# A change to a kernel

A Trainium2 kernel in Tile. Each change is traced through the code before it is run; then its result is given, and at the end why.

## The inputs

From the reference program:

~~~python
D_MODEL = 1024
BATCH = 1
SEQ = 4096
DEPTH = 1
DEC_BATCH = 8
DEC_SEQ = 8
PAST_LEN = 4096
PAGE_SIZE = 128
HEAD_DIM = 64
ATTN_HEADS = D_MODEL // 128
KV_HEADS = max(1, ATTN_HEADS // 4)
Q_PER_KV = ATTN_HEADS // KV_HEADS
ATTN_DIM = ATTN_HEADS * HEAD_DIM
KV_DIM = KV_HEADS * HEAD_DIM
WINDOW = 128
ATTN_BLOCK = WINDOW
MEM_HEADS = 4
MEM_DIM = MEM_HEADS * HEAD_DIM
N_MEM = 256
CONV_DIM = D_MODEL - ATTN_DIM - MEM_DIM
CONV_W = 3
CONV_BUF = CONV_W - 1
MIX_DIM = CONV_DIM + ATTN_DIM + MEM_DIM
IN_DIM = 4 * CONV_DIM + 2 * ATTN_DIM + 2 * KV_DIM + 2 * MEM_DIM
RMS_EPS = 1e-6
kernel_name = "hymba_conv_swa_sink_memxattn_step"
_drawn_inputs = setup_inputs
def setup_inputs(seed: int = 0) -> dict:
    key = jax.random.key(seed)
    ks = jax.random.split(key, 20)
    f32 = jnp.float32
    nrm = lambda k, shp, sc: jax.random.normal(k, shp, f32) * sc
    return {
        "x_prompt": nrm(ks[0], (BATCH, SEQ, D_MODEL), 1.0),
        "x_sample": nrm(ks[1], (DEC_BATCH, DEC_SEQ, D_MODEL), 1.0),
        "mem_prompt": nrm(ks[2], (BATCH, N_MEM, D_MODEL), 1.0),
        "cache_win_k": nrm(ks[3], (DEPTH, DEC_BATCH, WINDOW, KV_HEADS, HEAD_DIM), 1.0),
        "cache_win_v": nrm(ks[4], (DEPTH, DEC_BATCH, WINDOW, KV_HEADS, HEAD_DIM), 1.0),
        "state_conv": nrm(ks[5], (DEPTH, DEC_BATCH, CONV_BUF, CONV_DIM), 1.0),
        "cache_mem_k": nrm(ks[6], (DEPTH, DEC_BATCH, N_MEM, MEM_HEADS, HEAD_DIM), 1.0),
        "cache_mem_v": nrm(ks[7], (DEPTH, DEC_BATCH, N_MEM, MEM_HEADS, HEAD_DIM), 1.0),
        "norm_pre": 1.0 + nrm(ks[8], (DEPTH, D_MODEL), 0.05),
        "norm_post": 1.0 + nrm(ks[9], (DEPTH, D_MODEL), 0.05),
        "norm_mem": 1.0 + nrm(ks[10], (DEPTH, D_MODEL), 0.05),
        "w_in": nrm(ks[11], (DEPTH, D_MODEL, IN_DIM), D_MODEL ** -0.5),
        "conv_w": nrm(ks[12], (DEPTH, CONV_W, CONV_DIM), CONV_W ** -0.5),
        "attn_sinks": nrm(ks[13], (DEPTH, ATTN_HEADS), 0.5),
        "w_mem_kv": nrm(ks[14], (DEPTH, D_MODEL, 2 * MEM_DIM), D_MODEL ** -0.5),
        "w_out": nrm(ks[15], (DEPTH, MIX_DIM, D_MODEL), MIX_DIM ** -0.5),
    }
def setup_inputs(seed=0):
    import zlib
    import numpy as np
    out = dict(_drawn_inputs(seed))
    spreads = {}
    factors = {'attn_sinks': 8.0}
    for name, (base, spread) in spreads.items():
        noise = np.random.default_rng([zlib.crc32(name.encode()), seed]).standard_normal(out[name].shape)
        drawn = base * np.exp(spread * noise) if base else spread * noise
        out[name] = jnp.asarray(drawn.astype(out[name].dtype))
    for name, factor in factors.items():
        out[name] = (out[name] * factor).astype(out[name].dtype)
    return out
~~~

## The kernel

This version passes the check below. Parts that the changes do not touch are left out, as marked.

~~~python
from contextlib import ExitStack
import concourse.bass as bass
import concourse.tile as tile
from concourse import mybir
from concourse.masks import make_identity
from concourse._compat import with_exitstack
F32 = mybir.dt.float32
F32R = mybir.dt.float32r
U8 = mybir.dt.uint8
AF = mybir.ActivationFunctionType
ALU = mybir.AluOpType
AX = mybir.AxisListType
P = 128
D = 1024
KT = D // P
KH = KT // 2
HD = 64
NS = 64
NB = 8
NT = 4096 + NS
HW = 260
XR = 320
NBLK = NT // (2 * HW)
CT = 256
NCH = 4096 // CT
# ... lines 26 to 32 left out
def f(ap):
    return ap.bitcast(F32)
@with_exitstack
def hybrid_layer(ctx: ExitStack, tc: tile.TileContext, a: dict):
    nc = tc.nc
    TE, V, S, G, DMA = nc.tensor, nc.vector, nc.scalar, nc.gpsimd, nc.sync
    const = ctx.enter_context(tc.tile_pool(name="const", bufs=1))
    tiny = ctx.enter_context(tc.tile_pool(name="tiny", bufs=3))
# ... lines 41 to 64 left out
    hxp = pa.enter_context(tc.tile_pool(name="hx", bufs=4))
# ... lines 66 to 69 left out
    def z_pool(where, name, w=2):
        return where.enter_context(tc.tile_pool(name=name, bufs=1))
    def open_phase(ph):
# ... lines 73 to 82 left out
        else:
            tp = [own.enter_context(tc.tile_pool(name=f"t2{n}", bufs=3)) for n in "ab"]
            z = [z_pool(own, n) for n in ("z8", "z9", "y0", "y1", "z10", "y2")]
            zp[2], zp[1] = [z[0], z[1], z[4]], [z[2], z[3], z[5]]
        if ph < 2:
            tp = own.enter_context(tc.tile_pool(name=f"t{ph}", bufs=(7, 9)[ph]))
# ... lines 89 to 112 left out
        for fn in late:
# ... lines 114 to 131 left out
        copy = S.copy(w[:, 0], raw)
# ... lines 133 to 137 left out
        raw = temp(f"wr{ph}_{qi}{o}")[:, :512]
# ... lines 139 to 228 left out
        for half in range(2):
# ... lines 230 to 253 left out
        in_turn(V.tensor_tensor(x, x, rb.unsqueeze(1).to_broadcast([P, KH, HW]), op=ALU.mult))
# ... lines 255 to 273 left out
        V.tensor_tensor(lo, src, f(hi), op=ALU.subtract)
        return hi, lo
    def product(w, h, bank, first=True, last=True):
# ... lines 277 to 285 left out
        add = lambda dst, other: V.tensor_tensor(dst, c, other, op=ALU.add)
# ... lines 287 to 314 left out
        V.tensor_tensor(lo, z, f(hi), op=ALU.subtract)
# ... lines 316 to 326 left out
        S.activation(th, z, AF.Tanh, scale=0.5)
        V.scalar_tensor_tensor(th, th, 1.0, z, op0=ALU.add, op1=ALU.mult)
# ... lines 329 to 337 left out
        S.activation(th, zg, AF.Tanh, scale=0.5)
        V.scalar_tensor_tensor(zg, th, 1.0, zg, op0=ALU.add, op1=ALU.mult)
# ... lines 340 to 344 left out
        V.scalar_tensor_tensor(zg, zb, 0.5, zg, op0=ALU.mult, op1=ALU.mult)
# ... lines 346 to 375 left out
    def finish(ph, b, zz, second):
        jobs = []
        for qi, pair in enumerate(PHASES[ph]):
            z, ct = zz[qi // 2][second][:, qi % 2], pair[second]
            if ct < 8:
                if not second and qi % 2:
                    jobs.append(lambda z=z, c=ct // 4: finish_conv_gate(b, c, z))
                elif second and qi % 2:
                    z1, z2 = zz[qi // 2]
                    zq = z1[:, 0], z2[:, 0], z1[:, 1], z2[:, 1]
                    jobs.append(lambda zq=zq, c=ct // 4: finish_conv(b, c, *zq))
            elif ct == 13:
                jobs.append(lambda z=z: finish_v(b, z))
            elif ct in (8, 9, 14, 15, 16, 17):
                idx = ct - 6 if ct < 12 else ct - 10
                jobs.append(lambda z=z, idx=idx: finish_gate(b, z, idx))
            else:
                idx = 0 if ct == 12 else ct - 9 if ct < 12 else ct - 15
                jobs.append(lambda z=z, idx=idx: finish_parts(b, z, idx, second))
        return jobs
# ... lines 396 to 431 left out
        nph, nb = (ph, b + 1) if b + 1 < NBLK else (ph + 1, 0)
# ... lines 433 to 469 left out
    def first_fill(o, q, raw=None):
# ... lines 471 to 501 left out
        sums = lambda q, k: [lambda: first_sums(q, k)]
# ... lines 503 to 534 left out
        for nb, o in {(0, 1): [(0, "B12")], (0, 2): [(0, "B22")], (0, 3): [(1, "B11")], (0, 4): [(1, "B21")],
                      (0, 6): [(1, "B12")], (0, 7): [(1, "B22")], (1, 2): [(2, "B11")], (1, 3): [(2, "B21")],
                      (1, 4): [(2, "B12")], (1, 5): [(2, "B22")]}.get((b, s), ()):
            x_of(0, nb, o)
        row_queue()
    def plain_block(b):
        banks, zz[b] = {}, [[None, None], [None, None]]
        for s, (wo_, ho, tag) in enumerate(PLAIN):
# ... lines 543 to 545 left out
            row, half = 1 - s % 2, s // 4
# ... lines 547 to 560 left out
    in_order.enter_context(tc.manual_schedule(engines={mybir.EngineType.PE, mybir.EngineType.DVE, mybir.EngineType.SP,
                                                       mybir.EngineType.Activation, mybir.EngineType.Pool}))
    x_of(0, 0, "B11", 2)
    first_w("A21")
    S.mul(tiny.tile([P, 8], F32, tag="mx", name="table"), mhalf, 1.0)
# ... lines 566 to 568 left out
    for _ in range(9):
# ... lines 570 to 587 left out
    third = {}
    def third_start():
# ... lines 590 to 602 left out
        third["pre"] = right.enter_context(tc.tile_pool(name="pre", bufs=1, side="right"))
        parts = [third["pre"].tile([P, 12, P], F32, tag="q", name=f"mparts{i}", bufs=2) for i in range(2)]
# ... lines 605 to 613 left out
        third[k] = xm, wm
# ... lines 615 to 620 left out
        tc.keep_in_program_order(S.activation(t, t, AF.Square, accum_out=mss[:, i : i + 1]))
# ... lines 622 to 636 left out
        V.tensor_tensor(wl, wm, f(wh), op=ALU.subtract)
# ... lines 638 to 647 left out
        third["keys"] = third["mem"].tile([P, 512], F32, tag="wm", name="mkeys").rearrange("p (m n) -> p m n", m=2)
# ... lines 649 to 652 left out
    def mem_keys():
        mk, keys = third["mk"], third["keys"]
# ... lines 655 to 658 left out
        for hh in range(2):
            src = t[hh * 64 : hh * 64 + 64].rearrange("p j m k -> p j (m k)")
# ... lines 661 to 665 left out
    def third_jobs(b, p):
        n = NP_ * (b - 1) + p
        jobs = []
        at = {4 * k // 3: k for k in range(KT)}
# ... lines 670 to 690 left out
    def first_chunk():
        mem_stack.close()
        third["work"] = mem_stack.enter_context(tc.tile_pool(name="work", bufs=5, side="right"))
# ... lines 694 to 700 left out
        for left, right_, both in chunk.pairs():
# ... lines 702 to 706 left out
    def next_load(nph, q, o, dst=None):
# ... lines 708 to 727 left out
    def wo_load(j):
        h, k = divmod(j, KT)
        if 10 <= j < 14:
            if j % 2 == 0:
                third["raw"] = hxp.tile([P, KH, HW], F32, tag="hx", name=f"wor{j}").rearrange("p k n -> p (k n)")
            wo_raw[j] = third["raw"][:, 512 * (j % 2) : 512 * (j % 2) + 512]
        else:
            wo_raw[j] = third["work"].tile([P, 512], F32, tag="u", name=f"wor{j}")
# ... lines 736 to 740 left out
    last = NBLK - 1
# ... lines 742 to 753 left out
    def input_projection():
        for i, (ph, b, p) in enumerate(steps):
# ... lines 756 to 810 left out
            for q in quads:
# ... lines 812 to 820 left out
                for fn in jobs[done:upto]:
                    fn()
# ... lines 823 to 826 left out
            if p >= 5:
                ends = finish(ph, b, zz[b], p - 5)
# ... lines 829 to 831 left out
        for i in sorted(pending):
            for fn in pending[i]:
                fn()
        flush()
    chunks = {}
    def open_attention():
        nonlocal ps, mixp, places, vp, bp, yp, wt, sums
        own.close()
        mem_stack.close()
        psa.close()
        pa.close()
        ps = {tag: ctx.enter_context(tc.tile_pool(name=f"ps{tag}", bufs=n, space=bass.MemoryType.PSUM))
              for tag, n in (("w", 2), ("x", 1), ("z", 2))}
# ... lines 845 to 851 stand in the diff
        late = att.enter_context(tc.tile_pool(name="late", bufs=1))
        third["scol"] = late.tile([P, 2], F32, name="scol")
        third["zs"] = late.tile([P, 14, NS], F32, name="zs")
        DMA.dma_start(third["scol"][:, 0:1], a["sinkcol"])
    ps = mixp = places = vp = bp = yp = wt = sums = None
    att = ctx.enter_context(ExitStack())
    def psum(tag, name):
        if ps is None:
# ... lines 860 to 865 left out
    def work(shape, tag, name):
        if ps is None:
            return third["work"].tile(shape, F32, tag="u", name=name)
        return places[tag].tile(shape, F32, tag=tag, name=name)
    def both_values(o, left, right):
        n = len(left)
        for i in range(n):
            for half, steps in enumerate((left, right)):
# ... lines 874 to 883 stand in the diff
            self.t0 = NS + CT * c
            self.ts = slice(self.t0, self.t0 + CT)
        def load_values(self):
            pool = third["pre"] if self.c == 0 or self.c % 2 else bp["vT"]
            self.vT = pool.tile([P, CT], F32, tag="vT", name=f"vT{self.c}")
            DMA.dma_start(self.vT, vd[:, self.ts])
        def load_all_keys(self):
            self.kst = third["pre"].tile([P, 4, P + CT], F32R, tag="k", name="kst0")
            G.memset(f(self.kst[:, :, 0:P]), 0.0)
            self.fill_keys(G, self.kst[:, :, P:], NS, CT)
        def fill_keys(self, queue, dst, t0, n):
            for kvh in range(2):
                for half in range(2):
                    src = qd[:, 0, kvh * 64 : kvh * 64 + 64, t0 : t0 + n].rearrange("a p n -> p a n")
                    d = dst[half * 64 : half * 64 + 64, 2 * kvh : 2 * kvh + 2]
                    queue.dma_start(*((d, src) if queue is G else (f(d), f(src))))
        def load_keys(self, i):
            t = self.t0 + i * P
            pool = bp["k"] if i else third["pre"]
            self.ks[i] = pool.tile([P, 4, P + CT] if i == 0 else [P, 4, CT], F32R, tag="k", name=f"kst{self.c}_{i}")[:, :, :CT]
            self.fill_keys(G if self.c == 1 else DMA, self.ks[i], t - P, CT)
        def load_queries(self, i):
            self.q[i] = third["pre"].tile([P, 12, P], F32R, tag="q", name=f"q{self.c}_{i}", bufs=2)
            t = self.t0 + i * P
            heads = lambda part, j: qd[part, j : j + 2, :, t : t + P].rearrange("j (v d) n -> d j v n", v=2)
            for part in range(2):
                for n, (o, j) in enumerate(((0, 1), (4, 3), (8, 5))):
                    half = (n == 2) ^ part
                    dst, src = self.q[i][64 * half : 64 * half + 64, o : o + 4, :].rearrange("p (j v) n -> p j v n", v=2), heads(part, j)
                    if self.c > 1:
                        DMA.dma_start(f(dst), f(src))
                    else:
                        G.dma_start(dst, src)
        def load_mix(self):
            if self.c % 2 == 0:
                self.mix = place.rearrange("p a k n -> p (a k n)")[:, : KT * CT].rearrange("p (k n) -> p k n", k=KT)
            else:
                self.mix = mixp.tile([P, KT, CT], F32, tag="mix", name=f"mix{self.c}")
            DMA.dma_start(self.mix, md[:, :, self.ts].rearrange("k p n -> p k n"))
        def values(self, vt_prev):
            c = self.c
            self.vts = [vt_prev]
            for i in range(2):
                if c == 0:
                    vt = third["vt"] if i else third["work"].tile([P, P], F32, tag="v", name="vt0_0", bufs=1)
# ... lines 929 to 933 left out
        def value(self, i, t):
            TE.transpose(t, self.vT[:, i * P : i * P + P], ident)
            S.mul(self.vts[1 + i], t, 0.5)
        def pairs(self):
            w = [self.window_pair(i) for i in range(2)]
            x = [self.cross_pair(i, [both for _, _, both in w]) for i in range(2)]
            if self.c:
                w = [(left, right, lambda: None) for left, right, _ in w]
            return [w[0], x[0], w[1], x[1]]
        def cross_pair(self, j, band_values):
            c, pts = self.c, [[], []]
            def both():
                banks = two_banks("w", f"wo{c}_{j}") if c else None
                o = banks[:, 0, CT:] if c else psum("pv", f"xo{c}_{j}")[:, :CT]
                both_values(o, *([(third["mkv"][:, kt, j * P : (j + 1) * P], pts[hh][kt]) for kt in range(2)]
                                 for hh in range(2)))
                if c:
                    band_values[j](banks[:, :, :CT])
                gate = self.mix[:, 2 + j, :]
                V.tensor_tensor(gate, gate, o, op=ALU.mult)
            return *(self.cross_unit(2 * j + hh, pts[hh]) for hh in range(2)), both
        def cross_maximum(self, h, s):
            c, nb = self.c, CT // P
            mx, nm = (tiny.tile([P, 4], F32, tag=n, name=f"x{n}{c}_{h}") for n in ("mx", "nm"))
# ... lines 958 to 966 stand in the diff
            return p
        def cross_shares(self, h, p=None):
            nb, den = CT // P, self.rds[h]
            rd = self.rds[h] = tiny.tile([P, 4], F32, tag="rd", name=f"xrd{self.c}_{h}")
            V.reciprocal(rd[:, :nb], den[:, :nb])
            if p is not None:
                self.cross_factors(h, p)
        def cross_factors(self, h, p):
            for i in range(CT // P):
                G.tensor_scalar(p[:, i, :], p[:, i, :], self.rds[h][:, i : i + 1], 0.5, op0=ALU.mult, op1=ALU.mult)
        def cross_unit(self, h, pts):
            c, nb = self.c, CT // P
            s = psum("s", f"xs{c}_{h}").rearrange("p (b k) -> p b k", b=nb)
            for i in range(nb):
                for part in range(2):
                    TE.matmul(s[:, i, :], self.q[i][:, h], third["mk"][:, part, h, :], start=part == 0, stop=part == 1)
            p = self.cross_exps(h, s, self.cross_maximum(h, s))
# ... lines 984 to 987 left out
            pt = work([P, 2, CT], "p", f"xpt{c}_{h}")
            tt = two_banks("x", f"xt{c}_{h}") if c else None
            for kt in range(2):
                t = tt[:, kt] if c else psum("t", f"xt{c}_{h}_{kt}")
                for i in range(nb):
                    TE.transpose(t[:, i * P : (i + 1) * P], p[:, i, kt * P : (kt + 1) * P], ident)
                if c and h == 0:
                    self.value(kt, t[:, CT : CT + P])
                (S.copy if kt else V.tensor_copy)(pt[:, kt], t[:, :CT])
                pts.append(pt[:, kt])
        def window_pair(self, i):
# ... lines 999 to 1001 left out
            def both():
# ... lines 1003 to 1007 left out
        def band_values(self, i, steps, o, gated=True):
            o = o.rearrange("p a (h q) -> p a h q", h=4)
            for n in range(2):
                for kvh in range(2):
                    cs = slice(64 * kvh, 64 * kvh + 64)
# ... lines 1013 to 1015 left out
            for n in range(2):
                for kvh in range(2):
                    cs, rs = slice(64 * kvh, 64 * kvh + 64), slice(64 - 64 * n, 128 - 64 * n)
# ... lines 1019 to 1026 left out
        def window_unit(self, i, kvh, steps):
            b = 2 * self.c + i
            first = b == 0
            sm = work([P, 4, P], "sm", f"sm{b}_{kvh}")
            ss = None if self.c == 0 else two_banks("w", f"ws{b}_{kvh}")
            for half in range(2):
                s = psum("s", f"ws{b}_{kvh}_{half}") if self.c == 0 else ss[:, half]
                s3 = s.rearrange("p (h k) -> p h k", h=2)
# ... lines 1035 to 1046 left out
        def window_exps(self, b, kvh, sm):
            mx = tiny.tile([P, 4], F32, tag="mx", name=f"wmx{b}_{kvh}")
            V.tensor_reduce(mx, sm, axis=AX.X, op=ALU.max)
            nm = tiny.tile([P, 4], F32, tag="nm", name=f"wnm{b}_{kvh}")
# ... lines 1051 to 1068 left out
        def window_masks(self, b, kvh, t, steps):
            i, first = b % 2, b == 0
            pt = work([P, 512], "pt", f"wpt{b}_{kvh}")
            S.copy(pt, t)
            p3 = pt.rearrange("p (h q) -> p h q", h=4)
            if not first:
                pv = work([P, 512], "pv", f"wpv{b}_{kvh}")
# ... lines 1076 to 1080 left out
        def window_scores(self, i):
# ... lines 1082 to 1087 left out
            for kvh, part in ((0, 0), (1, 0), (0, 1), (1, 1)):
                for _, col, bank in sorted(t for t in tasks if t[0] == kvh):
                    r = slice(64 * bank, 64 * bank + 64) if part else slice(0, P)
                    place = {"tile_position": (64 * bank, 0)} if part else {}
                    first = part == 0 and col == 0
                    TE.matmul(out(kvh, col, bank), q(kvh, col, bank)[r], k(kvh, part)[r], start=first, stop=True,
                              skip_group_check=not first, **place)
            self.ws = w
        def window_probabilities(self, i):
            b, w = 2 * self.c + i, self.ws
            self.sms = [work([P, 4, P], "sm", f"sm{b}_{kvh}") for kvh in range(2)]
            for kvh, sm in enumerate(self.sms):
                s4, sm4 = w[kvh].rearrange("p a (h k) -> p a h k", h=2), sm.rearrange("p (a h) k -> p a h k", a=2)
                S.copy(sm4, s4[:, :, :, P : 2 * P])
                V.copy_predicated(sm4, third["wmask"].unsqueeze(1).to_broadcast([P, 2, 2, P]), s4[:, :, :, 0:P])
            dens = [self.window_exps(b, kvh, sm) for kvh, sm in enumerate(self.sms)]
            finish_block(True)
            for kvh, sm in enumerate(self.sms):
                self.window_shares(b, kvh, sm, *dens[kvh])
        def memory_scores(self, i):
            c = self.c
            x = two_banks("x", f"xs{c}_{i}").rearrange("p a (h k) -> p a h k", h=2)
            for h in range(4):
                q = self.q[i][:, h]
# ... lines 1112 to 1118 stand in the diff
            c, self.pts = self.c, []
            tx = two_banks("x", f"xt{c}_{i}")
            for j in range(2):
# ... lines 1122 to 1131 stand in the diff
            tw = two_banks("w", f"wt{b}")
            for kvh in range(2):
                for hh in range(4):
                    TE.transpose(tw[:, kvh, hh * P : (hh + 1) * P], self.sms[kvh][:, hh, :], ident)
            for kvh in range(2):
                self.window_masks(b, kvh, tw[:, kvh], self.steps[kvh])
        def products(self, i):
            banks = two_banks("x", f"wo{self.c}_{i}")
            o = banks[:, :, :CT].rearrange("p a (h q) -> p a h q", h=4)
            for n in range(2):
                for kvh in range(2):
                    cs, rs = slice(64 * kvh, 64 * kvh + 64), slice(64 - 64 * n, 128 - 64 * n)
                    v, p3 = self.steps[kvh][n]
                    TE.matmul(o[cs, 1 - n], v[rs, cs], p3[rs, :, 64 - 64 * n : 128 - 64 * n], start=True, stop=False,
                              tile_position=(64 - 64 * n, 64 * kvh))
            for n in range(2):
                for kvh in range(2):
                    cs = slice(64 * kvh, 64 * kvh + 64)
                    v, p3 = self.steps[kvh][n]
                    TE.matmul(o[cs, n], v[:, cs], p3[:, :, 64 * n : 64 * n + 64], start=False, stop=True,
                              tile_position=(0, 64 * kvh))
            for j in range(2):
                both_values(banks[:, 0, CT + j * P : CT + j * P + P],
                            *([(third["mkv"][:, kt, j * P : (j + 1) * P], self.pts[j][:, kt, hh]) for kt in range(2)]
                              for hh in range(2)))
            return banks
        def gates(self, i, banks):
            self.band_gate(i, banks[:, :, :CT].rearrange("p a (h q) -> p a h q", h=4))
            gate = self.mix[:, 2:4, i * P : i * P + P]
            V.tensor_tensor(gate, gate, banks[:, 0, CT:].rearrange("p (j n) -> p j n", j=2), op=ALU.mult)
    def half_load(h):
        c, i = divmod(h, 2)
        if c < NCH:
# ... lines 1165 to 1168 left out
            for fn in (queries, *keys) if c == 2 else (*keys, queries):
                fn()
    def transpose_to(dst, srcs, name):
# ... lines 1172 to 1176 left out
        S.copy(dst, t[: srcs[0][1], :off])
    def sample_tokens():
        zs, lo = third["zs"], work([P, 4, P], "sm", "zs_lo").rearrange("p a n -> p (a n)")[:, : 7 * NS].rearrange("p (a n) -> p a n", n=NS)
        cols = lambda x: x[:, :, :NS].rearrange("j p n -> p j n")
        for part, (q, k, m) in enumerate(((zs[:, 0:4], zs[:, 4:5], zs[:, 10:12]), (lo[:, 0:4], lo[:, 4:5], lo[:, 5:7]))):
            for dst, j0, j1 in ((q, 3, 7), (k, 0, 1), (m, 1, 3)):
                DMA.dma_start(dst, cols(f(qd[part, j0:j1])))
        DMA.dma_start(zs[:, 5], vd[:, :NS])
        DMA.dma_start(zs[:, 6:10], cols(md[4:8]))
        DMA.dma_start(zs[:, 12:14], cols(md[2:4]))
        V.tensor_tensor(zs[:, 0:5], zs[:, 0:5], lo[:, 0:5], op=ALU.add)
        V.tensor_tensor(zs[:, 10:12], zs[:, 10:12], lo[:, 5:7], op=ALU.add)
    def sample_mem(bh):
# ... lines 1190 to 1196 stand in the diff
        bs = slice(nb * bh, nb * bh + nb)
        for j in range(2):
            DMA.dma_start(km[j], a["cmk"][j][:, bs])
            DMA.dma_start(vm[:, j], a["cmv"][j][:, bs])
        G.memset(qb, 0.0)
        for j in range(2):
            for hh in range(2):
                r = slice(hh * 64, hh * 64 + 64)
                G.tensor_copy(qb[r, j, :, (2 * j + hh) * 8 : (2 * j + hh) * 8 + 8],
                              zs[r, 10 + j, :].rearrange("p (b t) -> p b t", b=NB)[:, bs])
        yield
        s = psum("s", f"sms{bh}")[:, :256]
        for b in range(nb):
# ... lines 1210 to 1212 left out
        mx, nm, den, rd = (tiny.tile([P, 4], F32, tag=n, name=f"sm{n}{bh}") for n in ("mx", "nm", "den", "rd"))
        V.tensor_reduce(mx[:, 0:1], s, axis=AX.X, op=ALU.max)
        V.tensor_scalar(nm[:, 0:1], mx[:, 0:1], -SCALE, None, op0=ALU.mult)
        S.activation(p, s, AF.Exp, bias=nm[:, 0:1], scale=SCALE, accum_out=den[:, 0:1])
        V.reciprocal(rd[:, 0:1], den[:, 0:1])
        V.tensor_scalar(p, p, rd[:, 0:1], None, op0=ALU.mult)
        yield
        transpose_to(pt, [(p[:, kt * P : (kt + 1) * P], P) for kt in range(2)], f"smt{bh}")
        pt = pt.rearrange("p (a c) -> p a c", a=2)
        yield
        o = psum("pv", f"smo{bh}")[:, :256]
        for b in range(nb):
            c0 = 32 * b
            for kt in range(2):
                TE.matmul(o[c0 : c0 + 32, :], pt[:, kt, c0 : c0 + 32], vm[:, kt, b, :], start=kt == 0, stop=kt == 1,
# ... lines 1228 to 1242 left out
    def sample_window():
        zs = third["zs"]
        keys = third["pre"].tile([P, 4, P + CT], F32, tag="k", name="skc").rearrange("p a n -> p (a n)")
# ... lines 1246 to 1248 left out
        raw = third["pre"].tile([P, 12, P], F32, tag="q", name="smaskf", bufs=2).rearrange("p a n -> p (a n)")[:, : 4 * 192]
        DMA.dma_start(raw, a["smask"].rearrange("p a n -> p (a n)"))
        scol = third["scol"]
        msk = bp["vT"].tile([P, 4 * CT], U8, tag="vT", name="smask")[:, : 4 * 192].rearrange("p (a n) -> p a n", a=4)
# ... lines 1253 to 1267 left out
        sm = [sms[i // 2][:, i % 2] for i in range(4)]
        both = []
        for half in range(2):
            s = psum("s", f"sws{half}")
            s3 = s.rearrange("p (h k) -> p h k", h=2)
# ... lines 1273 to 1278 left out
        for half, s3 in enumerate(both):
# ... lines 1280 to 1285 left out
        for half in range(2):
            V.copy_predicated(sms[half], msk[:, 2 * half : 2 * half + 2], third["negs"][:, :, 0:1].to_broadcast([P, 2, 192]))
            V.tensor_reduce(mx[:, 2 * half : 2 * half + 2], sms[half], axis=AX.X, op=ALU.max)
        nm = tiny.tile([P, 4], F32, tag="nm", name="swnm")
        V.tensor_scalar(nm, mx, -SCALE, scol[:, 1:2], op0=ALU.mult, op1=ALU.min)
        es = tiny.tile([P, 4], F32, tag="es", name="swes")
        S.activation(es, nm, AF.Exp, bias=scol[:, 0:1])
# ... lines 1293 to 1295 left out
        V.tensor_tensor(den, den, es, op=ALU.add)
# ... lines 1297 to 1301 left out
        pt = work([P, 512], "pt", "swpt")
# ... lines 1303 to 1305 left out
        pt = pt.rearrange("p (a b) -> p a b", a=4)
# ... lines 1307 to 1323 left out
    class Block:
# ... lines 1325 to 1331 left out
                self.xr = yp.tile([P, D], F32, tag="xr", name=f"xr{b}")
            DMA.dma_start(self.xr[:m], a["x_s"] if b == 32 else a["x_p"][b * P : (b + 1) * P, :])
        def split(self):
            parts = lambda n: wa.tile([P, 2, 512], F32R, tag="w", name=n).rearrange("p a (b n) -> p (a b) n", n=P)
            b = self.b
            if b == 32:
                both = mixp.tile([P, KT, CT], F32R, tag="mix", name="mh_s")
                hi, plus = both[:, :, :P], both[:, 0:2, P:]
                raw = sums["sum"].tile([P, 512], F32, tag="sum", name="sum_s")[:, : 2 * NS].rearrange("p (a n) -> p a n", a=2)
# ... lines 1341 to 1345 left out
                self.terms = [[(plus[:, k], wo[2 + k][0]) for k in range(2)] + [(own[k], third["wt"]["T4"][k]) for k in range(2)],
                              [(own[2 + k], third["wt"]["T3"][k]) for k in range(2)] + [(plus[:, k], wo[k][1]) for k in range(2)]]
# ... lines 1348 to 1350 left out
            src = chunks[b // 2].mix[:, :, (b % 2) * P : (b % 2) * P + P]
            hi, lo = parts(f"mh{b}"), parts(f"ml{b}")
            S.copy(hi, src)
            V.tensor_tensor(lo, src, f(hi), op=ALU.subtract)
            self.hl = [hi, lo]
        def run(self, starts):
            b, m = self.b, self.m
            yn = work([P, D], "yn", f"yn{b}")
            dst = a["o_ys"] if b == 32 else a["o_yp"][b * P : (b + 1) * P, :]
            st = tiny.tile([P, 4], F32, tag="ms", name=f"yst{b}")
            for p in range(2):
                cs = slice(512 * p, 512 * p + 512)
                acc = psum("z", f"y{b}_{p}")
                for k in range(KT):
# ... lines 1365 to 1370 left out
                    if (p, k) == (0, 5):
                        finish_block()
                    for i, (l, r) in enumerate(((0, 0), (1, 0), (0, 1))):
                        TE.matmul(acc, self.hl[l][:, k], wo[k][p][:, r], start=k + i == 0, stop=k + i == KT + 1)
                if m < P:
                    S.copy(yn[:m, cs], acc[m : 2 * m])
                    V.tensor_tensor(acc[:m], acc[:m], yn[:m, cs], op=ALU.add)
# ... lines 1378 to 1384 stand in the diff
            G.tensor_tensor(st[:m, 3:4], st[:m, 3:4], mhalf[:m, 0:1], op=ALU.pow)
        def finish(self, yn, st, dst, queued, last=False):
            m = self.m
            for cs in (slice(0, 512), slice(512, D)) if last else (slice(0, D),):
                x = V.scalar_tensor_tensor(self.xr[:m, cs], yn[:m, cs], st[:m, 3:4], self.xr[:m, cs], op0=ALU.mult, op1=ALU.add)
                if queued:
                    tc.keep_in_program_order(x)
                DMA.dma_start(dst[:, cs], self.xr[:m, cs])
    class Pair:
        def __init__(self, c):
            self.c = c
        def parts(self, name):
            return wa.tile([P, 2, 512], F32R, tag="w", name=f"{name}{self.c}").rearrange("p a (b n) -> p a b n", n=P)
        def mix(self, ks, n):
# ... lines 1399 to 1405 stand in the diff
            self.lows(self.a22, self.mix(slice(0, 2), 1))
            self.lows(self.a11, self.mix(slice(2, 4), 0))
        def sums_of(self, raw, t, *terms):
            raw = raw[:, : t.shape[2] * P].rearrange("p (b n) -> p b n", n=P)
            n = t.shape[2] // len(terms)
            for i, (x, y, op) in enumerate(terms):
                G.tensor_tensor(raw[:, n * i : n * i + n], x, y, op=op)
            self.lows(t, raw)
        def row_sums(self):
            t = self.parts("pr")
            self.rows = [t[:, :, 0:2], t[:, :, 2:4]]
            raw = sums["sum"].tile([P, 512], F32, tag="sum", name=f"sum{self.c}")
# ... lines 1418 to 1424 stand in the diff
        def column_differences(self):
            t = self.parts("pc")
            self.down = [t[:, :, 2:4], t[:, :, 0:2]]
            self.sums_of(self.y[1][:, 512:], t, (self.mix(slice(0, 4), 1), self.mix(slice(0, 4), 0), ALU.subtract))
        def load(self):
            self.blocks = [Block(2 * self.c + n) for n in range(2)]
            self.w = [None, None]
            for b in self.blocks:
                b.load()
        def run(self, starts, sample=lambda: None):
            c, last = self.c, self.c == NCH - 1
            t, at = third["wt"], [0]
            b11, b22 = [wo[2 + k][0] for k in range(2)], [wo[k][1] for k in range(2)]
            y = self.y = [work([P, D], "yn", f"yn{c}_{n}") for n in range(2)]
            st = [tiny.tile([P, 4], F32, tag="ms", name=f"yst{c}_{n}") for n in range(2)]
            left_, right_ = slice(0, 512), slice(512, D)
            s3, s4 = (sums[tag].tile([P, 512], F32, tag=tag, name=f"{tag}_{c}") for tag in ("s3", "s4"))
            def product(acc, a, ws, new, cs=left_):
                for k, w in enumerate(ws):
                    if cs.start == 0:
                        starts.get(at[0], lambda: None)()
                        at[0] += 1
                    for i, (l, r) in enumerate(((0, 0), (1, 0), (0, 1))):
                        first = new and k + i == 0
                        TE.matmul(acc, a[:, l, k], w[:, r, cs], start=first, stop=k == len(ws) - 1 and i == 2, skip_group_check=not new)
            def square(n, p, src, junk):
                S.activation(junk, src, AF.Square, scale=float(D) ** -0.5, accum_out=st[n][:, p : p + 1])
            def done(n, p, acc):
                cs = (left_, right_)[p]
                V.tensor_tensor(y[n][:, cs], acc, gpost[:, cs], op=ALU.mult)
                square(n, p, acc, acc)
# ... lines 1456 to 1469 stand in the diff
            S.copy(s3, c12)
# ... lines 1471 to 1488 stand in the diff
            product(c11, self.w[0], plain(0, range(4, 8)), False)
            added(0, 0, c11, y[0][:, left_], s4)
            ends(0)
            if not last:
# ... lines 1493 to 1499 stand in the diff
            sample()
            for p in range(2):
                cs = slice(256 * p, 256 * p + 256)
                c22 = psum("z", f"y{c}_c22_{p}")[:, :256]
# ... lines 1504 to 1510 stand in the diff
                else:
                    self.blocks[1].factor(st[1], 2)
                (V if p else G).tensor_tensor(y[1][:, half], y[1][:, half], gpost[:, half], op=ALU.mult)
# ... lines 1514 to 1533 stand in the diff
            third["wt"][o][k] = t
    def weight_load(o, k):
        t = third["wt"][o][k] = wo[k][0] if o == "T7" else wo[2 + k][1]
        DMA.dma_start(f(t), f(td[o][k]))
    PLAIN_PAIRS = 3
    LAST_EARLY = 2 * PLAIN_PAIRS + 2
    blocks = [Block(b) for b in range(2 * PLAIN_PAIRS)]
    pairs = {c: Pair(c) for c in range(PLAIN_PAIRS, NCH)}
# ... lines 1542 to 1549 left out
    def first_half(h):
        c, i = divmod(h, 2)
        before = (chunks[(h - 1) // 2], (h - 1) % 2) if 2 < h <= 2 * NCH else None
        if before:
            before[0].memory_transposes(before[1])
        if c < NCH:
# ... lines 1556 to 1560 left out
        if c < NCH:
# ... lines 1562 to 1564 left out
        if i == 0 and 1 < c < NCH:
            chunks[c].load_mix()
    def memory_half(h):
        c, i = divmod(h, 2)
        if c < NCH:
            chunks[c].memory_scores(i)
    def second_half(h):
        c, i = divmod(h, 2)
        if c < NCH:
            if i == 0:
                chunks[c].values(chunks[c - 1].vts[2])
            chunks[c].window_turns(i)
            half_load(h + 2)
            if i == 0:
                t = two_banks("w", f"vtp{c}")[:, 0].rearrange("p (a n) -> p a n", a=4)
                for n in range(2):
# ... lines 1581 to 1588 stand in the diff
    def at(n, fn):
        what.setdefault(n, []).append(fn)
    for h, n in first_at.items():
        at(n, lambda h=h: first_half(h))
    for h, n in second_at.items():
        at(n, lambda h=h: second_half(h))
    for h, n in memory_at.items():
# ... lines 1596 to 1604 stand in the diff
    for c, p in pairs.items():
# ... lines 1606 to 1612 stand in the diff
        at(start_of(c - 1) + 6, p.load)
        if c == NCH - 1:
            at(e + 4, finish_block)
    def starts_of(n0, n):
        return {e: lambda now=now: [fn() for fn in now] for e in range(n) if (now := what.get(n0 + e))}
    def run(i):
        if i + 2 < len(blocks):
            blocks[i + 2].load()
        blocks[i].run({divmod(e, 8): fn for e, fn in starts_of(16 * i, 16).items()})
    stages = [sample_mem(0), sample_mem(1), sample_window()]
    sample_at = {}
    for i, quarters in enumerate(((10, 12, 13, 14, 15), (15, 17, 19, 20, 22), (6, 11, 13, 15))):
# ... lines 1625 to 1634 left out
    turn.enter_context(tc.manual_schedule(engines={mybir.EngineType.PE}))
    for i in range(2 * PLAIN_PAIRS):
        run(i)
    TAIL = NCH - 3
    sampled = Block(32)
    at(start_of(NCH - 1) + 10, sampled.load)
# ... lines 1641 to 1661 left out
def _layout(np, i):
# ... lines 1663 to 1707 left out
    for pr in range(4):
        bad[:, pr, :128] = np.arange(128)[None, :] <= t[:, None]
        nb, nt = np.arange(64) // 8, np.arange(64) % 8
# ... lines 1711 to 1748 left out
~~~

## The check

Each version is built for the chip and then run in the instruction-level simulator with its race detector on. The run must end, and the outputs must be finite and agree with the reference within bounds. A version can fail by a data race, a semaphore race, a deadlock, NaN or inf, wrong values, a read of memory that it has not written, or a refusal by the build. The simulator fills memory that was never written with NaN and refuses most reads of bytes that still belong to an earlier tile. Tile gives a tile its slot at its first write; tiles of one tag take their slots in the order in which the code first writes them, while other ready work may be reordered; a deadlock over slots is found when the kernel is built. The race detector takes semaphore waits and drains, with what follows from them, as order. Queue order serves between TensorE's matmuls and transposes, except in the row-tile case below; on another engine it does not order a compute instruction's write after an earlier compute instruction's read, whatever the distance. It also counts as data races, when nothing orders them, two engines on one PSUM bank and 32-partition quadrant, reads included; two matmuls from different row tiles of one tiling mode into one bank and quadrant; and two Pool instructions in which different Q7 cores both read or both write the same 16 partitions, the cores being counted from each operand's start partition. A wait on an engine's compute instruction covers its earlier compute instructions. Most reads of SBUF or PSUM bytes last written under another tensor's name are refused, padding included.

## Change 1, to the kernel above

~~~diff
--- before.py
+++ after.py
@@ -845,7 +845,7 @@
         vp = ctx.enter_context(tc.tile_pool(name="vp", bufs=4, side="right"))
         yp = ctx.enter_context(tc.tile_pool(name="yp", bufs=2, side="right"))
         wt = att.enter_context(tc.tile_pool(name="wt", bufs=6))
-        places = {tag: att.enter_context(tc.tile_pool(name=tag, bufs=2)) for tag in ("sm", "p", "yn", "pt", "pv")}
+        places = {tag: att.enter_context(tc.tile_pool(name=tag, bufs=1 if tag == "p" else 2)) for tag in ("sm", "p", "yn", "pt", "pv")}
         sums = {tag: att.enter_context(tc.tile_pool(name=tag, bufs=1)) for tag in ("s3", "s4", "sum")}
         bp = {"k": att.enter_context(tc.tile_pool(name="keys", bufs=1)), "vT": att.enter_context(tc.tile_pool(name="vT", bufs=1))}
         mixp = att.enter_context(tc.tile_pool(name="mixp", bufs=1))
@@ -874,10 +874,10 @@
                 v, p = steps[i]
                 cs = slice(64 * half, 64 * half + 64)
                 TE.matmul(o[cs], v[:, cs], p, start=i == 0, stop=i == n - 1, tile_position=(0, 64 * half))
-    left = [lambda queued: None]
+    left = []
     def finish_block(queued=False):
-        fn, left[0] = left[0], lambda queued: None
-        fn(queued)
+        while left:
+            left.pop(0)(queued)
     class Chunk:
         def __init__(self, c):
             self.c, self.rds, self.q, self.ks = c, {}, [None, None], [None, None]
@@ -958,9 +958,9 @@
             V.tensor_reduce(mx[:, :nb], s, axis=AX.X, op=ALU.max)
             V.tensor_scalar(nm[:, :nb], mx[:, :nb], -SCALE, None, op0=ALU.mult)
             return nm
-        def cross_exps(self, h, s, nm):
+        def cross_exps(self, h, s, nm, p=None):
             c, nb = self.c, CT // P
-            p = work([P, nb, 256], "p", f"xp{c}_{h}")
+            p = work([P, nb, 256], "p", f"xp{c}_{h}") if p is None else p
             den = self.rds[h] = tiny.tile([P, 4], F32, tag="den", name=f"xden{c}_{h}")
             for i in range(nb):
                 S.activation(p[:, i, :], s[:, i, :], AF.Exp, bias=nm[:, i : i + 1], scale=SCALE, accum_out=den[:, i : i + 1])
@@ -1112,7 +1112,8 @@
                 for part in range(2):
                     TE.matmul(x[:, h // 2, h % 2], q, third["mk"][:, part, h, :], start=part == 0, stop=part == 1)
             nms = [self.cross_maximum(2 * i + j, x[:, j]) for j in range(2)]
-            self.xps = [self.cross_exps(2 * i + j, x[:, j], nms[j]) for j in range(2)]
+            self.xp = work([P, 2, 2, CT], "p", f"xp{c}_{i}")
+            self.xps = [self.cross_exps(2 * i + j, x[:, j], nms[j], self.xp[:, j]) for j in range(2)]
             for j in range(2):
                 self.cross_shares(2 * i + j, self.xps[j])
         def memory_transposes(self, i):
@@ -1122,10 +1123,8 @@
                 for kt in range(2):
                     for hh in range(2):
                         TE.transpose(tx[:, j, kt * CT + hh * P : kt * CT + hh * P + P], self.xps[j][:, hh, kt * P : kt * P + P], ident)
-            for j in range(2):
-                pt = self.xps[j]
-                self.pts.append(pt.rearrange("p a (h n) -> p a h n", h=2))
-                (S.copy if j else V.tensor_copy)(pt, tx[:, j].rearrange("p (a n) -> p a n", a=2))
+            S.copy(self.xp.rearrange("p j a n -> p j (a n)"), tx)
+            self.pts = [p.rearrange("p a (h n) -> p a h n", h=2) for p in self.xps]
         def window_turns(self, i):
             b = 2 * self.c + i
             self.steps = [[], []]
@@ -1190,7 +1189,8 @@
         zs, nb = third["zs"], NB // 2
         km = [third["pre"].tile([P, 12, P], F32, tag="q", name=f"skm{bh}{j}", bufs=2).rearrange("p a n -> p (a n)")[:, : nb * CT]
               .rearrange("p (b n) -> p b n", b=nb) for j in range(2)]
-        first, second = (work([P, 2, CT], "p", f"smp{bh}{j}") for j in range(2))
+        both = work([P, 2, 2, CT], "p", f"smp{bh}")
+        first, second = both[:, 0], both[:, 1]
         p, on, pt = first[:, 0], first[:, 1], second[:, 0]
         qb = second[:, 1].rearrange("p (j b c) -> p j b c", j=2, b=nb)
         vm = place.rearrange("p a k n -> p (a k n)")[:, : KT * CT].rearrange("p (a b n) -> p a b n", a=2, b=nb)
@@ -1378,7 +1378,7 @@
                 V.tensor_tensor(yn[:m, cs], acc[:m], gpost[:m, cs], op=ALU.mult)
                 S.activation(acc[:m], acc[:m], AF.Square, scale=float(D) ** -0.5, accum_out=st[:m, p : p + 1])
             self.factor(st)
-            left[0] = lambda queued: self.finish(yn, st, dst, queued)
+            left.append(lambda queued: self.finish(yn, st, dst, queued))
         def factor(self, st, p=1):
             m = self.m
             V.tensor_scalar(st[:m, 3:4], st[:m, 0:1], st[:m, p : p + 1], EPS, op0=ALU.add, op1=ALU.add)
@@ -1399,7 +1399,7 @@
             return chunks[self.c].mix[:, ks, n * P : n * P + P]
         def lows(self, t, src):
             S.copy(t[:, 0], src)
-            V.tensor_tensor(t[:, 1], src, f(t[:, 0]), op=ALU.subtract)
+            return V.tensor_tensor(t[:, 1], src, f(t[:, 0]), op=ALU.subtract)
         def plain_parts(self):
             t = self.parts("pa")
             self.a11, self.a22 = t[:, :, 0:2], t[:, :, 2:4]
@@ -1418,7 +1418,7 @@
             self.sums_of(raw, t, *((self.mix(slice(2, 4), n), self.mix(slice(0, 2), n), ALU.add) for n in range(2)))
         def window_parts(self, n):
             t = self.w[n] = self.parts(f"pw{n}_")
-            self.lows(t, self.mix(slice(4, 8), n))
+            tc.keep_in_program_order(self.lows(t, self.mix(slice(4, 8), n)))
         def diagonal_sum(self):
             self.diagonal = self.parts("pd")[:, :, 0:2]
             self.sums_of(self.y[0][:, 512:], self.diagonal, (self.mix(slice(2, 4), 0), self.mix(slice(0, 2), 1), ALU.add))
@@ -1456,14 +1456,12 @@
             def added(n, p, acc, s, junk, cs=None):
                 cs = cs or (left_, right_)[p]
                 V.tensor_tensor(y[n][:, cs], acc, s, op=ALU.add)
-                if n == 1:
-                    finish_block(True)
                 square(n, p, y[n][:, cs], junk)
                 self.blocks[n].factor(st[n])
                 G.tensor_tensor(y[n][:, cs], y[n][:, cs], gpost[:, cs], op=ALU.mult)
             def ends(n):
                 b = self.blocks[n]
-                left[0] = lambda queued: b.finish(y[n], st[n], a["o_yp"][b.b * P : (b.b + 1) * P, :], queued, last and n == 1)
+                left.append(lambda queued: b.finish(y[n], st[n], a["o_yp"][b.b * P : (b.b + 1) * P, :], queued, last and n == 1))
             plain = lambda col, ks: [wo[k][col] for k in ks]
             c12, c21 = psum("z", f"y{c}_c12"), psum("z", f"y{c}_c21")
             product(c12, self.a11, t["T3"], True)
@@ -1471,18 +1469,18 @@
             product(c21, self.a22, t["T4"], True)
             S.copy(s4, c21)
             product(c12, self.rows[0], b22, False)
-            V.tensor_tensor(y[0][:, left_], s3, c12, op=ALU.subtract)
-            G.tensor_tensor(y[0][:, left_], y[0][:, left_], s4, op=ALU.add)
+            less = sums["sum"].tile([P, 512], F32, tag="sum", name=f"less{c}")
+            V.tensor_tensor(less, s3, c12, op=ALU.subtract)
+            G.tensor_tensor(y[0][:, left_], less, s4, op=ALU.add)
             product(c21, self.rows[1], b11, False)
-            less = sums["sum"].tile([P, 512], F32, tag="sum", name=f"less{c}")
-            V.tensor_tensor(less, s4, c21, op=ALU.subtract)
-            G.tensor_tensor(s3, s3, less, op=ALU.add)
+            V.tensor_tensor(s4, s4, c21, op=ALU.subtract)
+            G.tensor_tensor(s3, s3, s4, op=ALU.add)
             product(c12, self.w[0], plain(1, range(4, 8)), False)
             done(0, 1, c12)
             product(c21, self.w[1], plain(0, (4, 5)), False)
             c11 = psum("z", f"y{c}_c11")
             product(c11, self.diagonal, t["T1"], True)
-            V.tensor_tensor(s3, s3, c11, op=ALU.add)
+            V.tensor_tensor(y[1][:, right_], s3, c11, op=ALU.add)
             product(c21, self.w[1][:, :, 2:4], plain(0, (6, 7)), False)
             done(1, 0, c21)
             product(c11, self.down[1], t["T7"], False)
@@ -1493,7 +1491,7 @@
                 c22 = psum("z", f"y{c}_c22")
                 product(c22, self.down[0], t["T6"], True)
                 product(c22, self.w[1], plain(1, range(4, 8)), False)
-                added(1, 1, c22, s3, s4)
+                added(1, 1, c22, y[1][:, right_], s4)
                 ends(1)
                 return
             finish_block()
@@ -1504,7 +1502,7 @@
                 product(c22, self.down[0], t["T6"], True, cs)
                 product(c22, self.w[1], plain(1, range(4, 8)), False, cs)
                 half = slice(512 + 256 * p, 768 + 256 * p)
-                V.tensor_tensor(y[1][:, half], c22, s3[:, cs], op=ALU.add)
+                V.tensor_tensor(y[1][:, half], c22, y[1][:, half], op=ALU.add)
                 square(1, 1 + p, y[1][:, half], s4[:, cs])
                 if p == 0:
                     V.tensor_tensor(st[1][:, 0:1], st[1][:, 0:1], st[1][:, 1:2], op=ALU.add)
@@ -1514,20 +1512,26 @@
             ends(1)
     td = {o: [tc.dram_tile([P, 2, 512], F32R, name=f"td{o}{k}") for k in range(2)] for o in ("T6", "T7")}
     third["wt"] = {o: [None, None] for o in ("T1", "T3", "T4", "T6", "T7")}
-    def weight_sum(o, k):
-        x, y, op = {"T1": ((2, 0), (0, 1), ALU.add), "T3": ((2, 1), (0, 1), ALU.subtract), "T4": ((0, 0), (2, 0), ALU.subtract),
-                    "T6": ((2, 0), (2, 1), ALU.add), "T7": ((0, 0), (0, 1), ALU.add)}[o]
-        t = wt.tile([P, 2, 512], F32R, tag="w", name=f"wt{o}{k}")
-        raw = [sums[tag].tile([P, 512], F32, tag=tag, name=f"w{tag}{o}{k}") for tag in ("s3", "s4")]
+    raws_of = {}
+    def weight_raws(i, o, k):
+        x, y = {"T1": ((2, 0), (0, 1)), "T3": ((2, 1), (0, 1)), "T4": ((0, 0), (2, 0)), "T6": ((2, 0), (2, 1)), "T7": ((0, 0), (0, 1))}[o]
+        if i % 2:
+            raw = sums["sum"].tile([P, 512], F32, tag="sum", name=f"wsum{o}{k}"), third["zs"].rearrange("p a n -> p (a n)")[:, :512]
+        else:
+            raw = [sums[tag].tile([P, 512], F32, tag=tag, name=f"w{tag}{o}{k}") for tag in ("s3", "s4")]
+        raws_of[o, k] = raw
         for r, (kk, h) in zip(raw, (x, y)):
             DMA.dma_start(r, a["w_out"][kk + k][:, 512 * h : 512 * h + 512])
-        G.tensor_tensor(raw[0], raw[0], raw[1], op=op)
+    def weight_sum(o, k):
+        t = wt.tile([P, 2, 512], F32R, tag="w", name=f"wt{o}{k}")
+        x, y = raws_of.pop((o, k))
+        tc.keep_in_program_order(V.tensor_tensor(x, x, y, op=ALU.subtract if o in ("T3", "T4") else ALU.add))
         if o == "T7":
-            S.mul(t[:, 0], raw[0], -1.0)
-            V.scalar_tensor_tensor(t[:, 1], raw[0], -1.0, f(t[:, 0]), op0=ALU.mult, op1=ALU.subtract)
+            tc.keep_in_program_order(S.mul(t[:, 0], x, -1.0))
+            V.scalar_tensor_tensor(t[:, 1], x, -1.0, f(t[:, 0]), op0=ALU.mult, op1=ALU.subtract)
         else:
-            S.copy(t[:, 0], raw[0])
-            V.tensor_tensor(t[:, 1], raw[0], f(t[:, 0]), op=ALU.subtract)
+            tc.keep_in_program_order(S.copy(t[:, 0], x))
+            V.tensor_tensor(t[:, 1], x, f(t[:, 0]), op=ALU.subtract)
         if o in td:
             DMA.dma_start(f(td[o][k]), f(t))
         else:
@@ -1581,8 +1585,8 @@
                     TE.transpose(t[:, n], chunks[c].vT[:, n * P : n * P + P], ident)
                 for n in range(2):
                     S.mul(chunks[c].vts[1 + n], t[:, n], 0.5)
-    first_at = {2: 4, 3: 20, 4: 34, 5: 48, 6: 62, 7: 76, 8: 90}
-    first_at |= {h: start_of((h - 3) // 2) + 8 + 15 * ((h - 3) % 2) for h in range(9, 2 * NCH + 1)}
+    first_at = {2: 4, 3: 20, 4: 34, 5: 48, 6: 62, 7: 76, 8: 89}
+    first_at |= {h: start_of((h - 3) // 2) + 6 + 15 * ((h - 3) % 2) for h in range(9, 2 * NCH + 1)}
     memory_at = {h: n + (7 if h == 2 else 5) for h, n in first_at.items()}
     second_at = {h: n + (12 if h == 2 else 9 if h > 9 and h % 2 == 0 else 8) for h, n in first_at.items()}
     what = {}
@@ -1596,9 +1600,10 @@
         at(n, lambda h=h: memory_half(h))
     for i in range(2 * PLAIN_PAIRS - 1):
         at(max(16 * i, first_at.get(i + 2, 0) + 2), lambda i=i: blocks[i + 1].split())
-    for n, o in enumerate(("T7", "T6", "T3", "T4", "T1")):
-        for k in range(2):
-            at(10 + 16 * n + 6 * k, lambda o=o, k=k: weight_sum(o, k))
+    for i in range(10):
+        o, k = ("T7", "T6", "T3", "T4", "T1")[i // 2], i % 2
+        at(2 + 8 * i, lambda i=i, o=o, k=k: weight_raws(i, o, k))
+        at(16 + 8 * i, lambda o=o, k=k: weight_sum(o, k))
     for k in range(2):
         at(32 * PLAIN_PAIRS - 12 + 2 * k, lambda k=k: weight_load("T7", k))
         at(32 * PLAIN_PAIRS - 3 + k, lambda k=k: weight_load("T6", k))
@@ -1606,7 +1611,7 @@
         e = start_of(c)
         at(e - 10, p.plain_parts)
         at(e - 3, p.row_sums)
-        at(e - 2, lambda p=p: p.window_parts(0))
+        at(e, lambda p=p: (p.window_parts(0), left.pop(0)(True) if len(left) > 1 else None))
         at(e + 2, lambda p=p: p.window_parts(1))
         at(e + 4, p.diagonal_sum)
         at(e + 8, p.column_differences)
~~~

### Trace

1. Hunks in order.
- `places`: tag `p` goes from two slots to one.
- `left`: a list drained by `finish_block`.
- `cross_exps`: optional destination `p`.
- `memory_scores`: one tile `xp` of `[P, 2, 2, CT]`, whose halves serve both pairs.
- `memory_transposes`: one ACT copy of both banks of `tx` into `xp`.
- `sample_mem`: one tile `both` replaces two.
- `Block.run`, `ends`: append to `left`.
- `lows` returns its V instruction; `window_parts` keeps it in order.
- `Pair.run`: `less` moves earlier, s4 takes the second difference, `y[1][:, right_]` takes the c11 sum; a `finish_block` leaves `added`.
- Weights: loads split from sums, odd ones in `sum` and `zs`; the sum moves from Pool to V.
- Schedule: `first_at`, weight steps, `window_parts(0)` at e with a pop.

2. Slots of `p`. Before: two slots of 2*256*4 = 2048 bytes. After: one of 2*2*256*4 = 4096 bytes, so space is equal. Can a second live tile deadlock? `xp` of half h is first written in `memory_scores` and last read by `products`, which needs the transposes of `first_half(h + 1)`; the next `xp` comes at `memory_at`, five steps after that first half. Formerly each half held both slots too. `cross_unit` holds p and pt together, but chunk 0 runs with `ps is None` and takes tag `u` of `third["work"]`. `sample_mem` held both slots before and holds one double slot now, so its lifetimes conflict no more than they did.

3. The joint copy. `S.copy(self.xp.rearrange("p j a n -> p j (a n)"), tx)` has shapes [P, 2, 512] on both sides. Column kt*256 + hh*128 of bank j lands at `xp[:, j, kt, hh*128]`, which is what `"p a (h n) -> p a h n"` then reads. Is one instruction over two banks legal? The Trainium skill's advanced-details page says trn2 reads several PSUM banks with one instruction. The copy overwrites what PE transposed from, but it needs `tx`, whose last transpose is later than all those reads. TensorE completes in order, so this closes.

4. `sample_mem`. p, on, pt and qb are four disjoint 256-column quarters of `both`. qb is cleared with `G.memset(qb, 0.0)` first; p is written by the Exp before its reads, pt by `transpose_to`. Nothing reads an unwritten quarter in the printed lines.

5. Pair step counts. The products with `cs.start == 0` take 2, 2, 2, 2, 4, 2, 2, 2, 2, 4, 2, 4, that is 30 steps. The first three pairs take 96, so `start_of(3)` is 96 and `start_of(4)` 126. `starts` callbacks fire before the matmuls of their step.

6. Does the delayed finish block a `yn` slot? There are two slots. Pair 3: block 5's finish is alone in `left`, so no pop at e = 96. `y[0]` takes block 4's slot, finished in block 5's run at (0, 5); it is first written by `diagonal_sum` at e+4. `y[1]` needs block 5's finish before `column_differences` at e+8. `window_probabilities` calls `finish_block(True)`; its call site is among left-out lines, most plausibly in `first_half`, here h = 9 at 102 = e+6.
Middle pair 8: `left` arrives with two, since `ends(0)` comes after step 23, past `first_half` at +21. The pop at e finishes block 0 before e+4; the rest goes at e+6, before e+8. Pair 14: h = 31 at +6 still has c = 15. Pair 15: no such half, but `at(e + 4, finish_block)` stands, before e+8. The `yn` order holds.

7. Other pending storage. `tiny` tag `ms` has three slots. The two `st` tiles of a pair are first written at step 12 or later, after the older finishes. `xr` has two slots in `yp`; a load at `start_of(c-1)+6` may wait for those finishes, but only PE is under the printed manual schedule at that point, so other DMA work may pass it. Which pool each xr takes is partly left out.

8. `Pair.run` algebra. Is any operand lost? `less = s3 - c12`, `y[0] left = less + s4`; then `s4 = s4 - c21`, and `s3 = s3 + s4` gives s3 + s4 - c21, as before. Pool reads old s4 before V rewrites it; those are tile accesses that get a wait. `y[1][:, right_] = s3 + c11` follows step 15. Its earlier tenant is the raw of `column_differences` at e+8, read by both instructions of `lows` and done with. `done(1, 0)` touches only the left half. The c22 adds read y[1] and write the same elements in place, one PSUM and one SBUF input. The values agree for both the last and the ordinary pair.

9. The `sum` slot. `row_sums` writes `sum{c}` at e-3 and its readers are issued there; `less{c}` follows step 5; the next `row_sums` is at offset 27. No cycle.

10. Weight raws. Raws i load at 2+8i and sum at 16+8i; the next load of the same parity is at 18+8i. For i = 0: 2, 16, next 18. For i = 5: 42, 56, next 58. Last, i = 9: 74, 88, before `row_sums` at 93. Even ones use s3 and s4, last at 80, before pair 3 at 96. Each release is issued before the load that needs it. `wt` has six slots for ten tiles; T7 and T6 (four) leave through their DMA to `td`, leaving T3, T4, T1 in six.

11. `zs` as scratch. 512 of its 14*64 = 896 columns are written by DMA before V reads them, under the same tile. Could `sample_tokens` have filled zs before step 88? Its call is left out; the printed sample stages sit near the tail, and `sample_tokens` rewrites every column 0 to 13 if it comes later. This stays open, though unlikely.

12. V operands of `weight_sum`: two fp32 SBUF inputs starting at partition 0, so no quadrant hazard. For T7, -x - hi is the low part of -x, as before. `weight_load("T7")` at 84 reads td from sums at 16 and 24, and T6 at 93 from 32 and 40.

13. Schedule shift. `plain_parts(4)` at 116 reads `mix(2:4, 0)`, gated after `first_half(9)` at 102 provided the gates sit there; `row_sums(4)` at 123 needs half 1, gated around `first_half(10)` at 117. Chunk 5's mix loads at 117, after pair 3's last mix read at 104. For chunk 4, loaded into `place` at 89, block 5 split at 64. `window_parts(0)` at e stays ahead of e+2, so the `wa` order is unchanged; w[0] is first used at step 8.

14. Kept instructions. V's kept weight sums, window lows and finishes each wait on work issued earlier, such as loads 14 steps before, or matmuls of an older pair. No cycle appears.

15. Forecast. The riskiest new access is the DMA of raw weights into `third["zs"]`, closed by full overwriting in `sample_tokens` if that runs late; next is the delayed finish against `yn`, closed by the pop at e, the +6 half and `at(e + 4, finish_block)`. No printed line leads to a failure; a slot deadlock through the unseen lines is the chief remaining risk.

Verdict before the run: it passes the check (chance of passing: 79 in 100).

### Result

The version passed the check.

## Why change 1 passed

A near version deadlocked:

~~~text
DeadlockException: Deadlock detected!
Tile sum3_13461 (needed by I-13462, InstTensorTensor from kernel.py::1412) is waiting for a slot of tag 'sum' of pool 'sum' (bufs=1); all of that tag's slots are held by wsumT11_13293.
Tile yn3_1_13513 (needed by I-13697, InstTensorTensor from kernel.py::1412) is waiting for a slot of tag 'yn' of pool 'yn' (bufs=2); all of that tag's slots are held by yn3_0_13512, yn5_13249.
Tile xr7_13117 (needed by I-13118, InstDMACopy from kernel.py::1333) is waiting for a slot of tag 'xr' of pool 'yp' (bufs=2); all of that tag's slots are held by xr5_12696, xr6_13115.
[cut]
~~~

From that version to this one:

~~~diff
--- before.py
+++ after.py
@@ -1603,6 +1603,6 @@
     for i in range(10):
         o, k = ("T7", "T6", "T3", "T4", "T1")[i // 2], i % 2
-        at(2 + 9 * i, lambda i=i, o=o, k=k: weight_raws(i, o, k))
-        at(16 + 9 * i, lambda o=o, k=k: weight_sum(o, k))
+        at(2 + 8 * i, lambda i=i, o=o, k=k: weight_raws(i, o, k))
+        at(16 + 8 * i, lambda o=o, k=k: weight_sum(o, k))
     for k in range(2):
         at(32 * PLAIN_PAIRS - 12 + 2 * k, lambda k=k: weight_load("T7", k))
~~~

The tightest place is the single slot of tag `sum`, which one raw of each odd weight now shares with `row_sums` and `less`. In this version `at(16 + 8 * i, lambda o=o, k=k: weight_sum(o, k))` puts the last weight sum (i = 9, T1, k = 1) at step 88. Pair 3 starts at 96, and `at(e - 3, p.row_sums)` first writes `sum3` at 93. So every reader of `wsumT11` is issued before `sum3` needs the slot.

In the near version the factor 9 puts that last sum at 16 + 81 = 97. Its `weight_raws` at 83 takes the slot, but `sum3` wants it at 93, four steps before the lines that read and free `wsumT11`. The sum is a V instruction under `tc.keep_in_program_order`. The message says this directly: `sum3_13461` waits for the slot "held by wsumT11_13293". Which later instruction closes the cycle is not named; likely it is the kept V chain, since `window_parts(0)` at 96 keeps its low ahead of the sum at 97, and its tile of tag `w` is first written only after that of `row_sums`, which needs `sum3`. The `yn` and `xr` lines of the message likely follow from that stall.

The deciding rule, from the check's text and the message: tiles of one tag take their slot at first write, and with one slot a tile must have its last reader placed where nothing behind the next tile blocks it.

On a chip. No chip run of this version is shown, and a pass in the simulator leaves that open.

The trace in hindsight. Step 10 decided it: sums at 16+8i, "Last, i = 9: 74, 88, before `row_sums` at 93", which recounts correctly; with factor 9 it would be 83 and 97. Step 9 took up the `sum` slot for the pairs, and step 10 supplied the weights' side. Step 6 rested on a guess, that the call of `window_probabilities` is "most plausibly in `first_half`"; steps 7, 11 and 13 left pool, `sample_tokens` and gate sites on left-out lines. The pass settles that no slot deadlock arises there and that `zs` as scratch gives right values in the simulator. The closing step ranked `zs` and `yn` as riskiest, while the near version's message first names `sum`.

To carry over. When a one-slot tag gains a new user on a step schedule, compute the last user's final read step and check that it comes before the next tenant's first write step, or else that nothing behind that tenant blocks the read, at the last loop index too.
